# A change to a kernel

A Trainium2 kernel in Tile. Each change is traced through the code before it is run; then its result is given, and at the end why.

## The inputs

From the reference program:

~~~python
D_MODEL = 1024
BATCH = 1
SEQ = 256
DEPTH = 1
MEM_LEN = 256
POOL_WINDOWS = (2, 4, 8, 16)
POOL_GROUPS = 4
POOL_GROUP_DIM = D_MODEL // 8
POOL_DIM = POOL_GROUPS * POOL_GROUP_DIM
MLA_HEADS = 8
QK_NOPE_DIM = 128
QK_ROPE_DIM = 64
V_HEAD_DIM = 128
Q_LORA_RANK = 384
KV_LORA_RANK = 256
MLA_V_DIM = MLA_HEADS * V_HEAD_DIM
ROPE_THETA = 10000.0
Q_BLOCK = 128
XATTN_HEADS = 4
XATTN_HEAD_DIM = 128
XATTN_DIM = XATTN_HEADS * XATTN_HEAD_DIM
N_BRANCHES = 3
IN_SPLIT_SIZES = (POOL_DIM, Q_LORA_RANK, KV_LORA_RANK, QK_ROPE_DIM, XATTN_DIM, N_BRANCHES * D_MODEL)
D_IN = sum(IN_SPLIT_SIZES)
N_GROUPS = 4
EXPERTS_PER_GROUP = 8
N_EXPERTS = N_GROUPS * EXPERTS_PER_GROUP
TOP_K = 2
D_EXPERT = D_MODEL // 4
MOE_BLOCK = 128
RMS_EPS = 1e-6
NEG_INF = -1e30
N_HEADS = 16
HEAD_DIM = D_MODEL // N_HEADS
N_MIXERS = 2
CHUNK = 64
LEFT_CHUNKS = 8
BAND = (LEFT_CHUNKS + 1) * CHUNK
REL_CLIP = 128
N_REL = (CHUNK - 1) + REL_CLIP + 1
N_A_LAYERS = (DEPTH + N_MIXERS - 1) // N_MIXERS
def setup_inputs(seed=0):
    out = dict(first_inputs(seed))
    for name, value in second_inputs(seed + 1).items():
        if name != "x":
            out[name + "_2"] = value
    return out
def setup_inputs(seed=0):
    import zlib
    import numpy as np
    out = dict(_drawn_inputs(seed))
    spreads = {}
    factors = {'gate_b': 3.337,
     'mem_norm_g': 2.777,
     'b_router_group': 8.0,
     'b_router_expert': 2.71,
     'g_post_mix_2': 3.501,
     'g_pre_ffn_2': 3.595,
     'g_post_ffn_2': 4.84}
    for name, (base, spread) in spreads.items():
        noise = np.random.default_rng([zlib.crc32(name.encode()), seed]).standard_normal(out[name].shape)
        drawn = base * np.exp(spread * noise) if base else spread * noise
        out[name] = __import__('jax').numpy.asarray(drawn.astype(out[name].dtype))
    for name, factor in factors.items():
        out[name] = (out[name] * factor).astype(out[name].dtype)
    return out
~~~

## The kernel

This version passes the check below. Parts that the changes do not touch are left out, as marked.

~~~python
import math
from collections import deque
from contextlib import ExitStack
import numpy as np
import concourse.bass as bass
import concourse.tile as tile
from concourse import mybir
from concourse.bass import ds
from concourse._compat import with_exitstack
F32 = mybir.dt.float32
F32R = mybir.dt.float32r
BF = mybir.dt.bfloat16
I32 = mybir.dt.int32
AF = mybir.ActivationFunctionType
OP = mybir.AluOpType
AX = mybir.AxisListType.X
EPS = 1e-6
NEG = -1.0e30
CAP = 32
C_ID, C_IOTA, C_IOT0, C_INVF, C_MASK, C_LST, C_END = 0, 128, 160, 192, 224, 352, 480
GAINS = [("mix_norm_g", 1024), ("q_norm_g", 384), ("kv_norm_g", 256), ("mem_norm_g", 1024),
         ("ffn_norm_g", 1024), ("final_norm_g", 1024), ("g_pre_mix_2", 1024), ("g_post_mix_2", 1024),
         ("g_pre_ffn_2", 1024), ("g_post_ffn_2", 1024), ("b_router_group", 4), ("b_router_expert", 32)]
G_OFF = {}
# ... lines 25 to 28 left out
G_LEN = _o
def _chunk_list():
    r = np.arange
    c = [("kv", "w_in", 0, 8, r(896, 1152)), ("q0", "w_in", 0, 8, r(512, 768)),
# ... lines 33 to 35 left out
         ("uqn0", "w_uq", 0, 3, np.concatenate([h * 192 + r(128) for h in range(0, 4)])),
         ("uqn1", "w_uq", 0, 3, np.concatenate([h * 192 + r(128) for h in range(4, 8)])),
         ("mk0", "w_mem_kv", 0, 8, r(0, 256)), ("mk1", "w_mem_kv", 0, 8, r(256, 512)),
         ("xq0", "w_in", 0, 8, r(1216, 1472)), ("xq1", "w_in", 0, 8, r(1472, 1728)),
         ("u0", "w_in", 0, 8, r(0, 256)), ("u1", "w_in", 0, 8, r(256, 512)),
         ("mv0", "w_mem_kv", 0, 8, r(512, 768)), ("mv1", "w_mem_kv", 0, 8, r(768, 1024))]
    def gate(i, j):
        return [(f"ga{i}_{j}", "w_in", 0, 8, 1728 + i * 1024 + j * 256 + r(256))]
    c += gate(0, 0)
    for i, (n, src, kt) in enumerate((("brp", "w_br_pool", 4), ("brm", "w_br_mla", 8), ("brx", "w_br_mem", 4))):
        for j in range(4):
            if i < 2 or j < 3:
                c += gate(i + (j == 3), (j + 1) % 4)
            c += [(f"{n}{j}", src, 0, kt, j * 256 + r(256))]
# ... lines 50 to 53 left out
    def qkv(n, g):
        return [(f"b{n}{g}", "w_qkv_2", 0, 8, "qkv".index(n) * 1024 + g * 256 + r(256))]
    for g in range(4):
        c += qkv("k", g) + qkv("q", g) + qkv("v", g)
    for g in range(4):
        c += [(f"bo{g}", "w_o_2", g * 256, 2, r(1024))]
    for i in range(12):
        if i < 11:
# ... lines 62 to 76 left out
C_LEN = _o
# ... lines 78 to 82 left out
    c[:, C_LST:C_LST + 128] = i[:, None] < i[None, :]
    c[:, C_IOTA:C_IOTA + 32] = np.arange(1, 33)
    c[:, C_IOT0:C_IOT0 + 32] = np.arange(32)
    c[:, C_INVF:C_INVF + 32] = (1.0 / (10000.0 ** (np.arange(0, 64, 2) / 64.0))).astype(np.float32)
    s = np.arange(256)
    pool = np.zeros((128, 4, 384), np.float32)
    for g, w in enumerate((2, 4, 8, 16)):
        d = s[None, :] - s[:, None]
        a = np.where((d >= 0) & (d < w), 1.0 / np.minimum(s + 1, w)[None, :], 0.0) - (d == 0)
        pool[:, g, :256] = a[:128]
        pool[:, g, 256:] = a[128:, 128:]
    return c, pool.reshape(128, 1536)
def layout(I):
    f = lambda n: np.ascontiguousarray(np.asarray(I[n]))
    W = {n: f(n)[0] for n in ("w_in", "w_uq", "w_uk", "w_uv", "w_mem_kv", "w_br_pool", "w_br_mla", "w_br_mem", "w_out",
                              "w_qkv_2", "w_o_2", "w_gate_2", "w_up_2", "w_down_2")}
    wd = np.empty(C_LEN, np.float32)
    for name, src, k0, kt, cols in CHUNKS:
        o, n, i, m = C_OFF[name]
        a = W[src][k0:k0 + kt * 128][:, cols].reshape(kt, 128, len(cols)).transpose(1, 0, 2)
        wd[o:o + 128 * n * m].reshape(128, m, n)[:, i] = a.reshape(128, n)
    turned = lambda n: np.ascontiguousarray(f(n)[0].reshape(256, 8, 128).transpose(2, 1, 0).reshape(128, 2048))
    c, pool = _constants()
    gb = f("gate_b")[0].reshape(3, 8, 128).transpose(2, 0, 1).reshape(128, 24)
    psc = f("pool_scale")[0].reshape(4, 128).T
    gmx, gme = (f(n)[0].reshape(8, 128).T for n in ("mix_norm_g", "mem_norm_g"))
    q, k = np.arange(128)[:, None], np.arange(128)[None, :]
    rb = f("rel_bias_2")[0]
    diag = rb[:, np.clip(q - k, -63, 128) + 63]
    diag = np.where((q < 64) & (k >= 64), np.float32(NEG), diag)
    off = rb[:, np.clip(q + 128 - k, -63, 128) + 63]
    bias = np.stack([off, diag], axis=2)
    return {
        "x": f("x")[0], "xT": turned("x"), "memT": turned("mem"),
        "pos": np.ascontiguousarray(f("positions")[0].reshape(2, 128).T),
        "wd": wd, "cst": c, "cpool": pool,
        "vecs": np.ascontiguousarray(np.concatenate([gb, psc, gmx, gme], axis=1)),
        "gains": np.concatenate([f(n).reshape(-1) for n, _ in GAINS]),
        "poolw": np.ascontiguousarray(f("pool_w")[0].transpose(1, 0, 2).reshape(128, 512)),
        "wr": np.ascontiguousarray(np.concatenate([f("w_router_group")[0], f("w_router_expert")[0]], axis=1).reshape(128, 288)),
        "bias": np.ascontiguousarray(bias.transpose(1, 0, 2, 3).reshape(128, 4096)),
        "weg": f("w_gate_e")[0], "weu": f("w_up_e")[0], "wed": f("w_down_e")[0],
    }
def body(ctx, tc, I, out, dbg=None, until=None, cfg=None):
    nc = tc.nc
    cfg = dict(dict(ia=0, ip=3, iw=(1, 3), io=2, s8=23, s4=2, s2=3, x1=2, s1=5, sm=16, la=2, la1=4, la2=2, la4=3, e2=2, e4=2, e5=4, laq=1, lq=(0, 1), lak=2, lav=2, warm=14, la3=(4, 5), dm=(17, 16, 12), d0=6, d1=3, d2=13, d3=14, at3=(1,0), db=14, d4=5, wide=2,
                    slow={"fg0", "fu0", "uqn1"}, native=set() | {f"eu{2 * i + 1}" for i in range(16)}), **(cfg or {}))
    dbg = dbg or {}
    SB = ctx.enter_context(tc.tile_pool(name="sb", bufs=1))
    PS = ctx.enter_context(tc.tile_pool(name="ps", bufs=8, space=bass.MemoryType.PSUM))
    ctx.enter_context(tc.manual_schedule())
    cnt = [0]
    def nm(s):
        cnt[0] += 1
        return f"{s}_{cnt[0]}"
    def slots(tag):
        def new(shape, dt=F32, name=tag):
            return SB.tile(shape, dt, tag=tag, bufs=cfg[tag], name=nm(name))
        return new
    s8, s4, s2, s1, sm = (slots(t) for t in ("s8", "s4", "s2", "s1", "sm"))
    def keep(shape, dt=F32, name="k"):
        n = nm(name)
        return SB.tile(shape, dt, tag=n, bufs=1, name=n)
    def bank(shape, dt=F32, name="ps"):
        return PS.tile(shape, dt, tag="ps", bufs=8, name=nm(name))
    def dump(name, t):
        if name in dbg:
            nc.gpsimd.dma_start(dbg[name], t)
    act, dve, pe, pool = nc.scalar, nc.vector, nc.tensor, nc.gpsimd
    def copy(eng, o, i):
        if eng is act:
            act.activation(o, i, AF.Copy)
        else:
            dve.tensor_copy(o, i)
    def split(hi, lo, src):
        act.activation(hi, src, AF.Copy)
        dve.tensor_sub(lo, src, hi.bitcast(F32))
    LAST = {f"ed{e}": None for e in range(28, 32)}
    bias = {}
    def load_bias(g, eng):
        bias[g] = s4([128, 4, 256], name="bias")
        eng.dma_start(bias[g].rearrange("p h k -> p (h k)"), I["bias"][:, 1024 * g:1024 * g + 1024])
    BY_K = {"kv", "q0", "q1", "mv0", "mv1", "u0", "u1", "bv0", "bv1", "bv2", "bv3", "fg0", "fu0"}
    class Stream:
        def __init__(self, items):
            self.items, self.raw, self.parts = items, {}, {}
            self.units, self.first = [], []
            for c, (n, ap, shape) in enumerate(items):
                self.first.append(len(self.units))
                whole = n[0] == "e" or n in cfg["native"] or int(np.prod(shape[1:])) <= 1024
                self.units += [(c, h, 1 if whole else 2) for h in range(1 if whole else 2)]
            self.nl = self.nu = self.i = 0
            self.depth, self.la, self.later = cfg["d0"], cfg["la"], None
        def load(self, pieces=1):
            n, ap, shape = self.items[self.nl]
# ... lines 178 to 197 left out
        def conv(self):
# ... lines 199 to 204 left out
            if nh == 2:
                if n in BY_K:
                    src = src[:, h * kt // 2:(h + 1) * kt // 2]
                else:
                    src = src[:, :, h * (w // kt) // 2:(h + 1) * (w // kt) // 2]
            if n[0] == "e" or n in cfg["native"]:
                self.parts[self.nu] = (src,)
            else:
# ... lines 213 to 215 left out
                act.activation(hi, src, AF.Copy)
                slow = n in cfg["slow"]
                if slow:
                    second = lambda: pool.tensor_tensor(out=lo, in0=src, in1=hi.bitcast(F32), op=OP.subtract)
                else:
                    second = lambda: dve.tensor_sub(lo, src, hi.bitcast(F32))
                if self.later is None or slow:
                    second()
                else:
                    self.later.append(second)
                self.parts[self.nu] = hi, lo
            if h == nh - 1:
                self.raw.pop(c)
            self.nu += 1
            while self.nl < min(c + 1 + self.depth, len(self.items)):
                self.load()
        def upto(self, n):
            while self.nu < min(n, len(self.units)):
                self.conv()
        def early(self, n):
            self.later = later = []
            self.upto(self.first[self.i + n])
            self.later = None
            return lambda: [f() for f in later]
        def halves(self, name):
            assert self.items[self.i][0] == name, (self.items[self.i][0], name)
            u = self.first[self.i]
            for h in range(self.units[u][2]):
                self.upto(u + h + 1 + self.la)
                yield self.parts.pop(u + h)
            self.i += 1
        def next(self, name):
            assert self.items[self.i][0] == name, (self.items[self.i][0], name)
            u = self.first[self.i]
            n = self.units[u][2]
            self.upto(u + n + self.la)
            self.i += 1
            return [self.parts.pop(u + h) for h in range(n)]
    def dense(cs):
        r = []
        for n, _, _, kt, cols in cs:
            o, w, i, m = C_OFF[n]
            r.append((n, I["wd"][o:o + 128 * w * m].rearrange("(p n) -> p n", p=128), (128, kt, len(cols))))
        return r
    def expert(n, e):
        j = 2 if n == "wed" else 8
        return [(f"e{n[2]}{e}", I[n][e].rearrange("(p j) f -> p (j f)", j=j), (128, j, 2048 // j))]
# ... lines 263 to 268 left out
    W = Stream(items)
    def wide_row(name, t, eng):
        o, w = G_OFF[name]
        eng.dma_start(t, bass.AP(tensor=I["gains"].tensor, offset=I["gains"].offset + o, ap=[[0, 128], [1, w]]))
    def gain(name, eng=pool, t=None):
        t = s4([128, G_OFF[name][1]], name="g") if t is None else t
        wide_row(name, t, eng)
        return t
    def rsqrt(m, r=None):
        n = m.shape[-1]
        t, y = sm([128, n]), sm([128, n])
        r = sm([128, n]) if r is None else r
        dve.tensor_scalar(r.bitcast(I32), m.bitcast(I32), -0.5, 0x5F3759DF, op0=OP.mult, op1=OP.add)
        dve.tensor_mul(t, r, r)
        dve.tensor_mul(y, t, m)
        dve.scalar_tensor_tensor(y, y, -10.0 / 3, y, op0=OP.add, op1=OP.mult)
        dve.scalar_tensor_tensor(r, y, 5.0, r, op0=OP.add, op1=OP.mult)
        dve.tensor_mul(t, r, r)
        dve.scalar_tensor_tensor(t, t, -27.0 / 1024, m, op0=OP.mult, op1=OP.mult)
        dve.scalar_tensor_tensor(r, t, 0.5625, r, op0=OP.add, op1=OP.mult)
        return r
    def rstd(ss, d):
        m = sm([128, ss.shape[-1]])
        dve.tensor_scalar(m, ss, 1.0 / d, EPS, op0=OP.mult, op1=OP.add)
        return rsqrt(m)
    def square_sum(src, acc):
        w = src.shape[-1]
        j = s2([128, 1024], BF, name="junk")
        act.activation(j[:, :w], src, AF.Square, accum_out=acc)
    def transposed(src, tt, b, hi, lo, whole=None):
        take_turned(turn(src, b), tt, b, hi, lo, whole)
    def turn(src, b):
        p = bank([128, 4, 128])
        for k in range(4):
            pe.transpose(p[:, k], src[:, (4 * b + k) * 128:(4 * b + k + 1) * 128], ident)
        return p
    def take_turned(p, tt, b, hi, lo, whole=None):
        o = [t[:, 4 * b:4 * b + 4, tt * 128:tt * 128 + 128] for t in (hi, lo, whole) if t is not None]
        if whole is not None:
            copy(act, o[2], p)
            p = o[2]
        split(o[0], o[1], p)
    def pieces(w, n0, n, kt):
        if w[0][0].shape[1] == kt:
            width = w[0][0].shape[2]
            c = slice(n0 % width, n0 % width + n)
            return [tuple(t[:, :, c] for t in w[n0 // width]) + (0,)]
        return [tuple(t[:, :, n0:n0 + n] for t in p) + (i * p[0].shape[1],) for i, p in enumerate(w)]
    def mm_tok(o, x, w, tt, n0=0, first=True, last=True, part="hl"):
        kt = x[0].shape[1]
        xs = slice(tt * 128, tt * 128 + 128)
        ps = pieces(w, n0, o.shape[-1], kt)
        if "h" in part:
            for hi, lo, k0 in ps:
                for k in range(hi.shape[1]):
                    pe.matmul(o, x[0][:, k0 + k, xs], hi[:, k], start=first and k0 + k == 0, stop=False)
                    pe.matmul(o, x[1][:, k0 + k, xs], hi[:, k], start=False, stop=False)
        if "l" in part:
            for hi, lo, k0 in ps:
                for k in range(hi.shape[1]):
                    pe.matmul(o, x[0][:, k0 + k, xs], lo[:, k], start=False, stop=last and k0 + k == kt - 1)
    def mm_col(o, x, w, b):
        kt = x[0].shape[1]
        (hi, lo, _), = pieces(w, b * 128, 128, kt)
        for k in range(kt):
            pe.matmul(o, hi[:, k], x[0][:, k], start=k == 0, stop=False)
            pe.matmul(o, hi[:, k], x[1][:, k], start=False, stop=False)
        for k in range(kt):
            pe.matmul(o, lo[:, k], x[0][:, k], start=False, stop=k == kt - 1)
    def col_chunk(name, x):
        p = bank([128, 2, 256])
        b = 0
        for w in W.halves(name):
            for i in range(w[0].shape[2] // 128):
                mm_col(p[:, b], x, [w], i)
                b += 1
        return p
    def tok_chunk(name, x):
        w = W.next(name)
        p = bank([128, 2, w[0][0].shape[2]])
        for tt in range(2):
            mm_tok(p[:, tt], x, w, tt)
        return p
    def accumulators():
        return [[bank([128, 512], name="acc") for _ in range(2)] for _ in range(2)]
    def k_part(w, acc, x, tt, first, last):
        for n in range(2):
            mm_tok(acc[tt][n], x, w, tt, n * 512, first, last)
    def k_chunk(name, acc, x, first, last):
        for n, w in enumerate(W.halves(name)):
            for tt in range(2):
                mm_tok(acc[tt][n], x, [w], tt, 0, first, last)
    cst, tri = keep([128, C_MASK], name="cst"), s1([128, 2, 128], name="tri")
    vecs = keep([128, 44], name="vecs")
    pos = keep([128, 2], I32, name="pos")
    X, mr = s8([128, 2, 1024], name="x"), s8([128, 8, 256], name="mr")
    g_qkv = s4([128, 640], name="g_qkv")
    g_q, g_kv = g_qkv[:, 0:384], g_qkv[:, 384:640]
    xr = s8([128, 8, 256], name="xr")
# ... lines 368 to 372 left out
    for tt in range(2):
# ... lines 374 to 383 left out
    nc.sync.dma_start(mr.rearrange("p k t -> p (k t)"), I["memT"])
    for _ in range(cfg["d0"] - 6):
        W.load()
    ident = cst[:, C_ID:C_ID + 128]
    mask = tri[:, 0]
    iota1 = cst[:, C_IOTA:C_IOTA + 32]
    def row_factors(r, eng=act):
        p = bank([128, 256])
        for tt in range(2):
            pe.matmul(p[:, tt * 128:tt * 128 + 128], r[:, tt:tt + 1].to_broadcast([128, 128]), ident, start=True, stop=True)
        t = s1([128, 256], name="rows")
        copy(eng, t, p)
        return t
    ss, mx = sm([128, 2]), keep([128, 2], name="mx")
    eps1 = keep([128, 1], name="eps")
    pool.memset(eps1, EPS)
    act.activation(ss[:, 0:1], eps1, AF.Copy)
    t, p = s1([128, 512], BF, name="warm"), bank([128, 512], name="warm")
    dve.memset(t, 1.0)
    for _ in range(cfg["warm"]):
        pe.matmul(p, t[:, 0:128], t, start=True, stop=True)
    p_kv = [bank([128, 256]) for _ in range(2)]
    hT = s8([128, 8, 256], F32R, name="hT"), s8([128, 8, 256], F32R, name="hT")
    W.la = 0
    def x_parts(k0):
        for k in range(k0, k0 + 4):
            g = vecs[:, 28 + k:29 + k]
            act.activation(hT[0][:, k], xr[:, k], AF.Copy, scale=g)
            dve.scalar_tensor_tensor(hT[1][:, k], xr[:, k], g, hT[0][:, k].bitcast(F32), op0=OP.mult, op1=OP.subtract)
    x_parts(0)
    w = W.next("kv")
    x_parts(4)
    for i, (hi, lo) in enumerate(w):
        for b in (hi, lo):
            for k in range(4 * i, 4 * i + 4):
                for a in range(2 if b is hi else 1):
                    for tt in range(2):
                        pe.matmul(p_kv[tt], hT[a][:, k, tt * 128:tt * 128 + 128], b[:, k % 4],
                                  start=(k, a) == (0, 0) and b is hi, stop=k == 7 and b is lo)
    cs = s2([128, 2, 2, 64], name="cs")
    cc, sn = cs[:, 0], cs[:, 1]
    posf = sm([128, 2])
    pool.tensor_copy(posf, pos)
    ang, kq, kh, kl, rr, wrap, part_c = [t[:, i] for t in (s1([128, 4, 2, 32], name="rope") for _ in range(2)) for i in range(4)][:7]
    MAGIC, PI = 12582912.0, 3.1415925
    for tt in range(2):
# ... lines 430 to 449 left out
    pool.tensor_scalar(r2, r2, PI, -PI, op0=OP.min, op1=OP.max)
    ssl, ssq = sm([128, 2]), sm([128, 2, 2])
    w = W.next("q0")
    for tt in range(2):
        square_sum(X[:, tt], ss[:, tt:tt + 1])
    for tt in range(2):
        square_sum(p_kv[tt], ssl[:, tt:tt + 1])
    dve.tensor_scalar(mx, ss, 1.0 / 1024, EPS, op0=OP.mult, op1=OP.add)
    W.la = cfg["la"]
    def latent_rstd(ss, d):
        dve.tensor_scalar(ss, ss, 1.0 / d, None, op0=OP.mult)
        dve.scalar_tensor_tensor(ss, mx, EPS, ss, op0=OP.mult, op1=OP.add)
        return rsqrt(ss)
    rl = latent_rstd(ssl, 256)
    ckv, cq = s2([128, 2, 256], name="ckv"), s4([128, 2, 384], name="cq")
    for tt in range(2):
# ... lines 466 to 468 left out
        for tt in range(2):
# ... lines 470 to 473 left out
    def latent(src, k0, kn, dst):
        p = bank([128, 2, 256])
        for k in range(kn):
            for tt in range(2):
                pe.transpose(p[:, k, tt * 128:tt * 128 + 128], src[:, tt, (k0 + k) * 128:(k0 + k + 1) * 128], ident)
        split(dst[0][:, k0:k0 + kn], dst[1][:, k0:k0 + kn], p[:, :kn])
    W.la = cfg["laq"]
# ... lines 481 to 483 left out
        for tt in range(2):
# ... lines 485 to 489 left out
    for tt in range(2):
# ... lines 491 to 494 left out
    for tt in range(2):
# ... lines 496 to 506 left out
    V = s8([128, 2, 1024], name="v")
    W.la = cfg["lav"]
    w = W.next("uv")
    W.la = cfg["la1"]
    for tt in range(2):
# ... lines 512 to 522 left out
    KVM = s8([128, 2, 1024], name="kvm")
    kmT = KVM[:, 0].rearrange("p (a b) -> p a b", a=4)
    VM = KVM[:, 1].rearrange("p (a b) -> p a b", a=2)
    def memk(i, p):
        dve.tensor_mul(kmT[:, 2 * i:2 * i + 2], p, rm_rows[:, None, :].to_broadcast([128, 2, 256]))
    def memv(i):
        p = tok_chunk(f"mv{i}", memT)
        for tt in range(2):
            act.activation(VM[:, tt, 256 * i:256 * i + 256], p[:, tt], AF.Copy, scale=rm[:, tt:tt + 1])
    def rope(o, src, tt, nh):
        t = s2([128, 8, 64], name="rt")[:, :nh]
        dve.tensor_mul(o, src, cc[:, tt, None, :].to_broadcast([128, nh, 64]))
        dve.tensor_mul(t[:, :, 0:32], src[:, :, 32:64], sn[:, tt, None, 0:32].to_broadcast([128, nh, 32]))
        dve.tensor_mul(t[:, :, 32:64], src[:, :, 0:32], sn[:, tt, None, 32:64].to_broadcast([128, nh, 32]))
        dve.tensor_add(o, o, t)
# ... lines 538 to 553 left out
    for tt in range(2):
# ... lines 555 to 557 left out
    QR = s8([128, 2, 1024], name="qr")
# ... lines 559 to 561 left out
    for tt in range(2):
# ... lines 563 to 571 left out
    W.depth = cfg["d1"]
    qnT = s8([128, 8, 256], name="qnT")
    def uqn(g):
        w = W.next(f"uqn{g}")
        for b in range(2):
            p = bank([128, 2, 256])
            for i in range(2):
                mm_col(p[:, i], cqT, w, 2 * b + i)
            copy(act, qnT[:, 4 * g + 2 * b:4 * g + 2 * b + 2], p)
# ... lines 581 to 584 left out
    for tt in range(2):
# ... lines 586 to 601 left out
    def soft_max(s, nh, scale, src=None):
        src = s if src is None else src
        mx, nx, su, rc = sm([128, 4]), sm([128, 4]), sm([128, 4]), sm([128, 4])
        dve.tensor_reduce(mx[:, :nh], src, axis=AX, op=OP.max)
        dve.tensor_scalar(nx[:, :nh], mx[:, :nh], -scale, None, op0=OP.mult)
        for h in range(nh):
            act.activation(s[:, h], src[:, h], AF.Exp, bias=nx[:, h:h + 1], scale=scale, accum_out=su[:, h:h + 1])
        return s, nh, su, rc
    def soft_div(s, nh, su, rc):
        dve.reciprocal(rc[:, :nh], su[:, :nh])
        for h in range(nh):
            dve.tensor_scalar(s[:, h], s[:, h], rc[:, h:h + 1], None, op0=OP.mult)
    class Heads:
        def __init__(self, g, pairs, score, mask_fn, scale, value, take):
            self.g, self.pairs, self.score, self.mask_fn = g, pairs, score, mask_fn
            self.scale, self.value, self.take = scale, value, take
            self.at = {h: (i, j) for i, hs in enumerate(pairs) for j, h in enumerate(hs)}
        def scores(self):
            self.p1 = [bank([128, 2, 256]) for _ in self.pairs]
            self.p0 = [bank([128, 2, 128]) for _ in self.pairs]
            for p, qt, n in ((self.p1, 1, 256), (self.p0, 0, 128)):
                for j in range(2):
                    for i, hs in enumerate(self.pairs):
                        self.score(p[i][:, j], 4 * self.g + hs[j], qt, n)
            t = s8([128, 3, 512], name="s")
            self.s1 = [t[:, i].rearrange("p (a b) -> p a b", a=2) for i in range(2)]
            self.s0 = t[:, 2].rearrange("p (a b) -> p a b", a=4)
        def soft(self):
            self.st = []
            for i in range(2):
                self.mask_fn(self.s1[i], self.p1[i], [4 * self.g + h for h in self.pairs[i]], 1)
                self.st.append(soft_max(self.s1[i], 2, self.scale))
            for k, hs in enumerate(self.pairs):
                self.mask_fn(self.s0[:, 2 * k:2 * k + 2], self.p0[k], [4 * self.g + h for h in hs], 0)
            self.st.append(soft_max(self.s0, 4, self.scale))
        def div(self):
            for st in self.st:
                soft_div(*st)
        def turn(self):
            self.pt = s8([128, 4, 384], name="pT")
            for h in range(4):
                b, j = self.at[h]
                pt = bank([128, 384])
                pe.transpose(pt[:, 128:256], self.s1[b][:, j, 0:128], ident)
                pe.transpose(pt[:, 256:384], self.s1[b][:, j, 128:256], ident)
                pe.transpose(pt[:, 0:128], self.s0[:, 2 * b + j], ident)
                copy(act if h % 2 else dve, self.pt[:, h], pt)
        def outputs(self):
            for i in range(2):
                po = bank([128, 2, 256])
                for h in (2 * i, 2 * i + 1):
                    self.value(po, 4 * self.g + h, self.pt[:, h])
                self.take(2 * self.g + i, po)
    def score_mla(o, h, qt, n):
        qs = slice(qt * 128, qt * 128 + 128)
        pe.matmul(o, qnT[:, h, qs], knT[:, h, 0:n], start=True, stop=False)
        pe.matmul(o, qrT[:, h // 2, qs], krT[:, h % 2, 0:n], start=False, stop=True)
    def mask_mla(s, p, hs, qt):
        if qt:
            copy(act, s[:, :, 0:128], p[:, :, 0:128])
        k = slice(128 * qt, 128 * qt + 128)
        dve.tensor_add(s[:, :, k], p[:, :, k], mask[:, None, :].to_broadcast([128, 2, 128]))
    def value_mla(po, h, pt):
        o = po[:, h % 2]
        vs = slice(h * 128, h * 128 + 128)
        pe.matmul(o, V[:, 0, vs], pt[:, 0:256], start=True, stop=False)
        pe.matmul(o[:, 128:256], V[:, 1, vs], pt[:, 256:384], start=False, stop=True)
    def take_mla(i, po):
        split(yT["mla"][0][:, 2 * i:2 * i + 2], yT["mla"][1][:, 2 * i:2 * i + 2], po)
    yT = {"mla": tuple(s8([128, 8, 256], F32R, name="mla") for _ in range(2))}
    XU = s8([128, 2, 1024], name="xu")
    xqT = XU[:, 0].rearrange("p (a b) -> p a b", a=4)
    u = XU[:, 1].rearrange("p (a b) -> p a b", a=2)
    def xq(i):
        dve.tensor_mul(xqT[:, 2 * i:2 * i + 2], col_chunk(f"xq{i}", hT), rx_rows[:, None, :].to_broadcast([128, 2, 256]))
    def up(i):
        p = tok_chunk(f"u{i}", hT)
        for tt in range(2):
            act.activation(u[:, tt, 256 * i:256 * i + 256], p[:, tt], AF.Copy, scale=rx[:, tt:tt + 1])
    gate = {}
    def gates(i, j):
        p = col_chunk(f"ga{i}_{j}", hT)
        gate[i, j] = t = s2([128, 2, 256], name="gate")
        dve.tensor_mul(t, p, rx_rows[:, None, :].to_broadcast([128, 2, 256]))
        for b in range(2):
            c = i * 8 + 2 * j + b
            act.activation(t[:, b], t[:, b], AF.Tanh, bias=hb[:, c:c + 1], scale=0.5)
# ... lines 689 to 704 left out
    A = [Heads(g, ((0, 1), (2, 3)), score_mla, mask_mla, 192 ** -0.5, value_mla, take_mla) for g in range(2)]
# ... lines 706 to 766 left out
    W.depth, W.la = cfg["d2"], cfg["la2"]
# ... lines 768 to 786 left out
    BIG = 3.0e38
    L = keep([128, 2, 40], name="L")
# ... lines 789 to 812 left out
    H = s8([128, 2, 1024], name="h2")
    ssx = sm([128, 2, 2])
    XG = [s4([128, 8, 128], name="xg") for _ in range(2)]
# ... lines 816 to 818 left out
    def seed(tt, n):
        acc2.append(bank([128, 512], name="acc"))
        pe.matmul(acc2[-1], ident, X1[:, tt, n * 512:n * 512 + 512], start=True, stop=False)
    def x1(tt, n):
        s = slice(n * 512, n * 512 + 512)
        dve.tensor_add(X1[:, tt, s], X1[:, tt, s], acc[tt][n])
        square_sum(X1[:, tt, s], ssx[:, tt, n:n + 1])
    def turn_x1(tt, b):
        p = bank([128, 4, 128])
        for k in range(4):
            pe.transpose(p[:, k], xj[tt][:, 4 * b + k], ident)
        return p
# ... lines 831 to 847 left out
    p_l = [bank([128, 36], name="logits") for _ in range(2)]
    dump("x1", X1)
    if until == "x1":
        return
    for tt in range(2):
# ... lines 853 to 857 left out
    for tt in range(2):
        act.activation(H[:, tt], X1[:, tt], AF.Copy, scale=r[:, tt:tt + 1])
    for tt in range(2):
        dve.scalar_tensor_tensor(L[:, tt, 0:4], p_l[tt][:, 0:4], r[:, tt:tt + 1], rb[:, 0:4], op0=OP.mult, op1=OP.add)
        dve.scalar_tensor_tensor(L[:, tt, 8:40], p_l[tt][:, 4:36], r[:, tt:tt + 1], rb[:, 4:36], op0=OP.mult, op1=OP.add)
    t = s1([128, 4, 64], name="router")
    em, er, ex = (t[:, i].rearrange("p (a b) -> p a b", a=2) for i in range(3))
    mg, me, eg, pen = (t[:, 3, 16 * i:16 * i + 16].rearrange("p (a b) -> p a b", a=2) for i in range(4))
    pen = pen[:, :, 0:4]
    for tt in range(2):
        dve.max(mg[:, tt], L[:, tt, 0:8])
    dve.tensor_copy(rpg[:, :, 0:1], mg[:, :, 0:1])
    for tt in range(2):
        dve.match_replace(eg[:, tt], rpg[:, tt], L[:, tt, 0:8], BIG)
    dve.tensor_scalar(pen, eg[:, :, 0:4], 0.5 * BIG, NEG, op0=OP.is_lt, op1=OP.mult)
    for tt in range(2):
        dve.tensor_add(em[:, tt].rearrange("p (g e) -> p g e", g=4), L[:, tt, 8:40].rearrange("p (g e) -> p g e", g=4),
                       pen[:, tt, :, None].to_broadcast([128, 4, 8]))
    for tt in range(2):
        dve.max(me[:, tt], em[:, tt])
    dve.tensor_copy(rpe[:, :, 0:2], me[:, :, 0:2])
    for tt in range(2):
        dve.match_replace(er[:, tt], rpe[:, tt], em[:, tt], BIG)
    M = keep([128, 2, 32], BF, name="M")
# ... lines 882 to 892 left out
    OH = {}
    def onehot(q):
        t = s1([128, 2, 4, 32], name="oh")
        for tt in range(2):
            dve.tensor_tensor(out=t[:, tt], in0=rk[:, tt, 4 * q:4 * q + 4, None].to_broadcast([128, 4, 32]),
                              in1=iota1[:, None, :].to_broadcast([128, 4, 32]), op=OP.is_equal)
        OH[q] = t
    onehot(0)
    def gather(q):
        hj = [H[:, tt].rearrange("p (q j) -> p j q", j=8) for tt in range(2)]
        for b in range(2):
            p = bank([128, 4, 128], name="gat")
            for k in range(4):
                for tt in range(2):
                    pe.matmul(p[:, k], hj[tt][:, 4 * b + k], OH[q][:, tt].rearrange("p e s -> p (e s)"), start=tt == 0, stop=tt == 1)
            if b:
                dve.tensor_mul(XG[q % 2][:, 4:8], p, gcol[:, 4:8, None].to_broadcast([128, 4, 128]))
            else:
                for k in range(4):
                    act.activation(XG[q % 2][:, k], p[:, k], AF.Copy, scale=gcol[:, k:k + 1])
    nm1 = sm([128, 2, 2])
    sg, s12 = sm([128, 2]), sm([128, 2])
    dve.tensor_scalar(nm1[:, :, 0], mg[:, :, 0], -1.0, None, op0=OP.mult)
    dve.tensor_scalar(nm1[:, :, 1], me[:, :, 0], -1.0, None, op0=OP.mult)
    jg = sm([128, 4])
    for tt in range(2):
        act.activation(jg, L[:, tt, 0:4], AF.Exp, bias=nm1[:, tt, 0:1], accum_out=sg[:, tt:tt + 1])
# ... lines 920 to 925 left out
    for tt in range(2):
        dve.tensor_scalar(Wt[:, tt], ex[:, tt], s12[:, tt:tt + 1], None, op0=OP.mult)
    dve.scalar_tensor_tensor(Wov, rk, float(CAP), Wt, op0=OP.is_gt, op1=OP.mult)
    most, mosti = sm([128, 1]), keep([128, 1], I32, name="mosti")
    dve.tensor_reduce(most, p_r[:, 2], axis=AX, op=OP.max)
    dve.tensor_copy(mosti, most)
    dump("L", L); dump("Wt", Wt); dump("rk", rk)
    def overflow():
        hT = XG[1]
        a, fw = s1([128, 2, 128], name="fa"), [s2([128, 256], name="fw") for _ in range(2)]
        gb, pw = [bank([128, 128]) for _ in range(2)], bank([128, 512])
        ec, wc, ws = keep([128, 1], name="ec"), sm([128, 1]), keep([128, 32], name="ws")
        for tt in range(2):
            hj = H[:, tt].rearrange("p (q j) -> p j q", j=8)
# ... lines 940 to 964 left out
    def guard():
        rv = nc.values_load(mosti[0:1, 0:1], min_val=0, max_val=256)
        with tc.If(rv > CAP):
            overflow()
    W.la, W.depth = 0, cfg["dm"][0]
    W.upto(W.first[W.i] + 1)
    gather(0)
    PT, G = {}, {}
    def combine_weights(q):
        p = bank([128, 256], name="ptp")
        o = OH.pop(q)
        for tt in range(2):
            t = s1([128, 4, 32], name="ohw")
            pool.tensor_tensor(out=t, in0=o[:, tt], in1=Wt[:, tt, 4 * q:4 * q + 4, None].to_broadcast([128, 4, 32]),
                               op=OP.mult)
            pe.transpose(p[:, tt * 128:tt * 128 + 128], t.rearrange("p e s -> p (e s)"), ident)
        PT[q] = s1([128, 256], name="pt")
        copy(act, PT[q], p)
    def gate_up(q, n, width):
        if n == "g":
            G[q] = bank([128, 2, 256], name="gu")
        for e0 in range(0, 4, width):
            w = {e: W.next(f"e{n}{4 * q + e}")[0][0] for e in range(e0, e0 + width)}
            for k in range(8):
                for e in w:
                    s = slice(32 * e, 32 * e + 32)
                    pe.matmul(G[q][s, int(n == "u")], XG[q % 2][:, k, s], w[e][:, k], start=k == 0, stop=k == 7)
    def act_mul(q):
        g = G.pop(q)
        sl, a = s1([128, 256], name="silu"), s1([128, 2, 128], name="act")
        act.activation(sl, g[:, 0], AF.Silu)
        dve.tensor_mul(a, sl.rearrange("p (q j) -> p j q", j=2), g[:, 1].rearrange("p (q j) -> p j q", j=2))
        return a
    def act_T(q, a):
        t = bank([128, 2, 128], name="aT")
        for j in range(2):
            pe.transpose(t[:, j], a[:, j], ident)
        G[q] = s1([128, 2, 128], name="at")
        copy(act, G[q], t)
    def down(q, w, y, c=0, n=512):
        for j in range(2):
            for e in w:
                s = slice(32 * e, 32 * e + 32)
                pe.matmul(y[s, :n], G[q][:, j, s], w[e][:, j, c:c + n], start=j == 0, stop=j == 1)
    def take_down(q, y, eng, c=0, n=512):
        copy(eng, Y[:, q % 2, c:c + n], y[:, :n])
    def combine(q, c=0, n=512, tts=(0, 1)):
        for tt in tts:
            pe.matmul(acc[tt][c // 512][:, c % 512:c % 512 + n], PT[q][:, tt * 128:tt * 128 + 128], Y[:, q % 2, c:c + n],
                      start=False, stop=q == 7 and (c + n) % 512 == 0)
    for q in range(8):
        W.depth = cfg["dm"][min(q, len(cfg["dm"]) - 1)]
        width = 4 if q < cfg["wide"] else 2
        gate_up(q, "g", width)
        if q < 7:
# ... lines 1020 to 1024 left out
        if q == 5:
            GG = s8([128, 2, 1024], name="gg")
# ... lines 1027 to 1029 left out
        if q == 7:
            W.depth = cfg["d4"]
        a = act_mul(q)
        if q:
# ... lines 1034 to 1047 left out
        else:
            Y = s8([128, 2, 1024], name="Y")
# ... lines 1050 to 1052 left out
        for e0 in range(0, 4, width):
            w = {e: W.next(f"ed{4 * q + e}")[0][0] for e in range(e0, e0 + width)}
            down(q, w, y[0])
            if q < 7:
# ... lines 1057 to 1060 left out
    XF, XP = s8([128, 2, 1024], name="x2g"), s8([128, 2, 1024], name="x2gg")
    sa, sb = sm([128, 2, 2]), sm([128, 2, 2])
    hT = s8([128, 8, 256], F32R, name="hT"), s8([128, 8, 256], F32R, name="hT")
    def xp(tt, n):
        s = slice(n * 512, n * 512 + 512)
        dve.tensor_mul(XP[:, tt, s], acc[tt][n], g_fp[:, s])
    combine(7)
    for tt in range(2):
# ... lines 1069 to 1075 left out
    take_down(7, y, dve, 768, 256)
    pt.append(turn(XP[:, 1], 0))
    hl = [[t[:, 4 * b:4 * b + 4, tt * 128:tt * 128 + 128] for t in hT] for b in range(2) for tt in range(2)]
    for tt in range(2):
# ... lines 1080 to 1082 left out
    for tt in range(2):
# ... lines 1084 to 1086 left out
    for tt in range(2):
# ... lines 1088 to 1090 left out
    for tt in range(2):
        square_sum(acc[tt][1], sa[:, tt, 1:2])
    if "x2" in dbg:
        for tt in range(2):
            for n in range(2):
                t = s2([128, 512], name="dbg")
                copy(act, t, acc[tt][n])
                nc.gpsimd.dma_start(dbg["x2"][:, tt, n * 512:n * 512 + 512], t)
    if until == "x2":
        return
    second_k()
    W.la = cfg["la4"]
    second = W.early(cfg["e2"])
    second()
    for tt in range(2):
# ... lines 1106 to 1109 left out
    def factors_2():
        s, m = sm([128, 2, 2]), sm([128, 2, 2])
        dve.tensor_add(s[:, 0], sa[:, :, 0], sa[:, :, 1])
        dve.tensor_add(s[:, 1], sb[:, :, 0], sb[:, :, 1])
        dve.tensor_scalar(m[:, 0], s[:, 0], 1.0 / 1024, EPS, op0=OP.mult, op1=OP.add)
        dve.tensor_scalar(m[:, 1], s[:, 1], 1.0 / 1024, None, op0=OP.mult)
        dve.scalar_tensor_tensor(m[:, 1], m[:, 0], EPS, m[:, 1], op0=OP.mult, op1=OP.add)
        r = rsqrt(m.rearrange("p a b -> p (a b)"), keep([128, 4], name="r2"))
        r8 = keep([128, 2], name="r8")
        dve.tensor_scalar(r8, r[:, 2:4], 0.125, None, op0=OP.mult)
        return r[:, 0:2], r[:, 2:4], r8
    oT = s8([128, 8, 256], F32R, name="oT"), s8([128, 8, 256], F32R, name="oT")
    KQV = {}
    def proj(n, g):
        if n == "k":
            KQV[g] = s8([128, 3, 2, 256], name="kqv")
        return tok_chunk(f"bv{g}", hT) if n == "v" else col_chunk(f"b{n}{g}", hT)
    def take(n, g, p):
        o = KQV[g][:, "kqv".index(n)]
        if n == "k":
            dve.tensor_mul(o, p, r12_rows[:, None, :].to_broadcast([128, 2, 256]))
        elif n == "q":
            copy(act, o, p)
        else:
            for tt in range(2):
                act.activation(o[:, tt], p[:, tt], AF.Copy, scale=r12[:, tt:tt + 1])
    def score_2(o, h, qt, n):
        b = 64 * (h % 2)
        t, i = KQV[h // 4], (h % 4) // 2
        pe.matmul(o, t[b:b + 64, 1, i, qt * 128:qt * 128 + 128], t[b:b + 64, 0, i, 0:n], start=True, stop=True)
    def mask_2(s, p, hs, qt):
        for i, h in enumerate(hs):
            dve.scalar_tensor_tensor(s[:, i], p[:, i], r8[:, qt:qt + 1], bias[h // 4][:, h % 4, 128 - 128 * qt:256],
                                     op0=OP.mult, op1=OP.add)
    def value_2(po, h, pt):
        b = 64 * (h % 2)
        v = KQV[h // 4][:, 2]
        vs = slice((h % 4) * 64, (h % 4) * 64 + 64)
        o = po[b:b + 64, 0]
        pe.matmul(o, v[:, 0, vs], pt[:, 0:256], start=True, stop=False)
        pe.matmul(o[:, 128:256], v[:, 1, vs], pt[:, 256:384], start=False, stop=True)
    def take_2(i, po):
        split(oT[0][:, i], oT[1][:, i], po[:, 0])
    def wo2(g, tt, w):
        k_part(w, acc2, tuple(t[:, 2 * g:2 * g + 2] for t in oT), tt, g == 0, g == 3)
    A = [Heads(g, ((0, 2), (1, 3)), score_2, mask_2, 1.0, value_2, take_2) for g in range(4)]
    second = W.early(1 + cfg["e2"])
    p = {"k": proj("k", 0)}
    r1, r12, r8 = factors_2()
    second()
    second = W.early(1 + cfg["e2"])
    p["q"] = proj("q", 0)
    r12_rows = row_factors(r12)
    for n in "kq":
        take(n, 0, p[n])
    second()
    take("v", 0, proj("v", 0))
    X3 = XF
    for tt in range(2):
        act.activation(X3[:, tt], XF[:, tt], AF.Copy, scale=r1[:, tt:tt + 1])
    dump("x3", X3)
    for g in range(3):
        A[g].scores()
        A[g].soft()
        if g < 2:
            load_bias(g + 2, act)
        take("k", g + 1, proj("k", g + 1))
        take("q", g + 1, proj("q", g + 1))
        A[g].div()
        take("v", g + 1, proj("v", g + 1))
        A[g].turn()
        A[g].outputs()
    A[3].scores()
    A[3].soft()
    GG = s8([128, 2, 1024], name="gg")
    g_po, g_pf = gain("g_post_mix_2", t=GG[:, 0]), gain("g_pre_ffn_2", t=GG[:, 1])
    acc2 = accumulators()
    for g in range(2):
        w = W.next(f"bo{g}")
        for tt in range(2):
            wo2(g, tt, w)
    A[3].div()
    w = [W.next("bo2")]
    wo2(2, 0, w[0])
    A[3].turn()
    A[3].outputs()
    w.append(W.next("bo3"))
    def square_sums(acc, n, ss=None):
        ss = sm([128, 2]) if ss is None else ss
        square_sum(acc[n], ss[:, n:n + 1])
        return ss
    def post_rstd(ss, eps, r):
        m = sm([128, 1])
        dve.scalar_tensor_tensor(m, ss[:, 0:1], 1.0 / 1024, eps, op0=OP.mult, op1=OP.add)
        dve.scalar_tensor_tensor(m, ss[:, 1:2], 1.0 / 1024, m, op0=OP.mult, op1=OP.add)
        return rsqrt(m, r)
    XP, X4 = s8([128, 2, 1024], name="x4g"), s8([128, 2, 1024], name="x4")
    hT = s8([128, 8, 256], F32R, name="hT"), s8([128, 8, 256], F32R, name="hT")
    r, ss4, m4, r4 = keep([128, 2]), sm([128, 2, 2]), keep([128, 2]), keep([128, 2])
    def x4_mul(tt, n):
        s = slice(n * 512, n * 512 + 512)
        dve.tensor_mul(X4[:, tt, s], acc2[tt][n], g_po[:, s])
    def x4(tt, ss):
        post_rstd(ss, eps1, r[:, tt:tt + 1])
        for n in range(2):
            s = slice(n * 512, n * 512 + 512)
            dve.scalar_tensor_tensor(X4[:, tt, s], X4[:, tt, s], r[:, tt:tt + 1], X3[:, tt, s], op0=OP.mult, op1=OP.add)
            dve.tensor_mul(XP[:, tt, s], X4[:, tt, s], g_pf[:, s])
    def x4_rstd(tt):
        m = m4[:, tt:tt + 1]
        for n in range(2):
            square_sum(X4[:, tt, n * 512:n * 512 + 512], ss4[:, tt, n:n + 1])
        dve.scalar_tensor_tensor(m, ss4[:, tt, 0:1], 1.0 / 1024, eps1, op0=OP.mult, op1=OP.add)
        dve.scalar_tensor_tensor(m, ss4[:, tt, 1:2], 1.0 / 1024, m, op0=OP.mult, op1=OP.add)
        rsqrt(m, r4[:, tt:tt + 1])
    wo2(3, 0, w[1])
    ss = square_sums(acc2[0], 1, square_sums(acc2[0], 0))
    for n in range(2):
        x4_mul(0, n)
    x4(0, ss)
    wo2(2, 1, w[0])
    wo2(3, 1, w[1])
    pt = [turn(XP[:, 0], b) for b in range(2)]
    ss = square_sums(acc2[1], 0)
    for b in range(2):
        x4_mul(1, b)
        take_turned(pt[b], 0, b, *hT)
    x4(1, square_sums(acc2[1], 1, ss))
    second = W.early(cfg["e5"])
    w = [W.next("fg0"), W.next("fu0")]
    pg, pu = bank([128, 2, 256]), bank([128, 2, 256])
    mm_tok(pg[:, 0], hT, w[0], 0)
    mm_tok(pu[:, 0], hT, w[1], 0)
    for b in range(2):
        transposed(XP[:, 1], 1, b, *hT)
    x4_rstd(0)
    mm_tok(pg[:, 1], hT, w[0], 1)
    x4_rstd(1)
    second()
    mm_tok(pu[:, 1], hT, w[1], 1)
    dump("x4", X4)
    g_pf2 = gain("g_post_ffn_2")
    FA = {}
    for i in range(12):
        if i < 11:
            if i % 2 == 0:
                fa = s8([128, 2, 2, 2, 256], F32R, name="fa")
            f = fa[:, i % 2]
            FA[i] = f[:, 0], f[:, 1]
            sg = s2([128, 2, 256], name="sg")
            if i == 0:
                for tt in range(2):
                    act.activation(sg[:, tt], pg[:, tt], AF.Silu, scale=r4[:, tt:tt + 1])
                dve.tensor_mul(sg, sg, pu)
            else:
                pg = col_chunk(f"fg{i}", hT)
                if i == 1:
                    r4_rows = row_factors(r4)
                dve.tensor_mul(sg, pg, r4_rows[:, None, :].to_broadcast([128, 2, 256]))
                act.activation(sg, sg, AF.Silu)
                if i == 1:
                    p = bank([128, 2, 256])
                    for b in range(2):
                        for tt in range(2):
                            pe.transpose(p[:, b, tt * 128:tt * 128 + 128], sg0[:, tt, b * 128:b * 128 + 128], ident)
                    split(*FA[0], p)
                pu = col_chunk(f"fu{i}", hT)
                dve.tensor_mul(sg, sg, pu)
                split(f[:, 0], f[:, 1], sg)
            sg0 = sg
        if i == 0:
            acc3 = accumulators()
        elif i < 10:
            k_chunk(f"fd{i - 1}", acc3, FA.pop(i - 1), i == 1, False)
    O = s8([128, 2, 1024], name="o")
    w = [W.next(f"fd{i}") for i in (9, 10)]
    dve.tensor_scalar(m4, m4, EPS, None, op0=OP.mult)
    for tt in range(2):
        for i in range(2):
            k_part(w[i], acc3, FA[9 + i], tt, False, i == 1)
        ss = square_sums(acc3[tt], 1, square_sums(acc3[tt], 0))
        for n in range(2):
            s = slice(n * 512, n * 512 + 512)
            if (tt, n) == (1, 1):
                act.activation(O[:, tt, s], acc3[tt][n], AF.Copy)
                pool.tensor_tensor(out=O[:, tt, s], in0=O[:, tt, s], in1=g_pf2[:, s], op=OP.mult)
            else:
# ... lines 1297 to 1302 left out
def kernel(**inputs):
# ... lines 1304 to 1307 left out
    I = {n: nc.dram_tensor(f"in_{n}_dram", a.shape, mybir.dt.from_np(a.dtype), kind="ExternalInput").ap()
         for n, a in arrays.items()}
    out = nc.dram_tensor("out_0_dram", (256, 1024), F32, kind="ExternalOutput").ap()
# ... lines 1311 to 1316 left out
~~~

## The check

Each version is built for the chip and then run in the instruction-level simulator with its race detector on. The run must end, and the outputs must be finite and agree with the reference within bounds. A version can fail by a data race, a semaphore race, a deadlock, NaN or inf, wrong values, a read of memory that it has not written, or a refusal by the build. The simulator fills memory that was never written with NaN and refuses most reads of bytes that still belong to an earlier tile. Tile gives a tile its slot at its first write; tiles of one tag take their slots in the order in which the code first writes them, while other ready work may be reordered; a deadlock over slots is found when the kernel is built. The race detector takes semaphore waits and drains, with what follows from them, as order. Queue order serves between TensorE's matmuls and transposes, except in the row-tile case below; on another engine it does not order a compute instruction's write after an earlier compute instruction's read, whatever the distance. It also counts as data races, when nothing orders them, two engines on one PSUM bank and 32-partition quadrant, reads included; two matmuls from different row tiles of one tiling mode into one bank and quadrant; and two Pool instructions in which different Q7 cores both read or both write the same 16 partitions, the cores being counted from each operand's start partition. A wait on an engine's compute instruction covers its earlier compute instructions. Most reads of SBUF or PSUM bytes last written under another tensor's name are refused, padding included.

## Change 1, to the kernel above

~~~diff
--- before.py
+++ after.py
@@ -125,8 +125,8 @@
     }
 def body(ctx, tc, I, out, dbg=None, until=None, cfg=None):
     nc = tc.nc
-    cfg = dict(dict(ia=0, ip=3, iw=(1, 3), io=2, s8=23, s4=2, s2=3, x1=2, s1=5, sm=16, la=2, la1=4, la2=2, la4=3, e2=2, e4=2, e5=4, laq=1, lq=(0, 1), lak=2, lav=2, warm=14, la3=(4, 5), dm=(17, 16, 12), d0=6, d1=3, d2=13, d3=14, at3=(1,0), db=14, d4=5, wide=2,
-                    slow={"fg0", "fu0", "uqn1"}, native=set() | {f"eu{2 * i + 1}" for i in range(16)}), **(cfg or {}))
+    cfg = dict(dict(ia=0, ip=3, iw=(1, 3), io=2, s8=23, s4=2, s2=3, x1=2, s1=5, sm=16, la=2, la1=4, la2=2, la4=3, e2=2, e4=2, e5=4, laq=1, lq=(0, 1), lak=2, lav=2, warm=14, la3=(4, 5), dm=(17, 16, 12), d0=6, d1=3, d2=13, d3=14, at3=(1,0), db=14, d4=5, d5=1, wide=2,
+                    slow={"uqn1"}, native=set() | {f"eu{2 * i + 1}" for i in range(16)}), **(cfg or {}))
     dbg = dbg or {}
     SB = ctx.enter_context(tc.tile_pool(name="sb", bufs=1))
     PS = ctx.enter_context(tc.tile_pool(name="ps", bufs=8, space=bass.MemoryType.PSUM))
@@ -1169,6 +1169,8 @@
         act.activation(X3[:, tt], XF[:, tt], AF.Copy, scale=r1[:, tt:tt + 1])
     dump("x3", X3)
     for g in range(3):
+        if g == 1:
+            W.depth = cfg["d5"]
         A[g].scores()
         A[g].soft()
         if g < 2:
@@ -1181,19 +1183,19 @@
         A[g].outputs()
     A[3].scores()
     A[3].soft()
+    A[3].div()
     GG = s8([128, 2, 1024], name="gg")
     g_po, g_pf = gain("g_post_mix_2", t=GG[:, 0]), gain("g_pre_ffn_2", t=GG[:, 1])
     acc2 = accumulators()
-    for g in range(2):
-        w = W.next(f"bo{g}")
-        for tt in range(2):
-            wo2(g, tt, w)
-    A[3].div()
-    w = [W.next("bo2")]
-    wo2(2, 0, w[0])
+    w = {0: W.next("bo0")}
+    for tt in range(2):
+        wo2(0, tt, w[0])
+    for g in (1, 2):
+        w[g] = W.next(f"bo{g}")
+        wo2(g, 0, w[g])
     A[3].turn()
     A[3].outputs()
-    w.append(W.next("bo3"))
+    w[3] = W.next("bo3")
     def square_sums(acc, n, ss=None):
         ss = sm([128, 2]) if ss is None else ss
         square_sum(acc[n], ss[:, n:n + 1])
@@ -1222,13 +1224,13 @@
         dve.scalar_tensor_tensor(m, ss4[:, tt, 0:1], 1.0 / 1024, eps1, op0=OP.mult, op1=OP.add)
         dve.scalar_tensor_tensor(m, ss4[:, tt, 1:2], 1.0 / 1024, m, op0=OP.mult, op1=OP.add)
         rsqrt(m, r4[:, tt:tt + 1])
-    wo2(3, 0, w[1])
+    wo2(3, 0, w[3])
     ss = square_sums(acc2[0], 1, square_sums(acc2[0], 0))
     for n in range(2):
         x4_mul(0, n)
     x4(0, ss)
-    wo2(2, 1, w[0])
-    wo2(3, 1, w[1])
+    for g in (1, 2, 3):
+        wo2(g, 1, w[g])
     pt = [turn(XP[:, 0], b) for b in range(2)]
     ss = square_sums(acc2[1], 0)
     for b in range(2):
~~~

### Trace

1. Hunks in order.
 - Config: adds `d5=1`; `slow` shrinks from {"fg0", "fu0", "uqn1"} to {"uqn1"}. This affects which engine and which moment writes the `lo` parts of fg0 and fu0 (SBUF).
 - `for g in range(3)`: at `g == 1` sets `W.depth = 1`, the raw prefetch distance (probably tag s8).
 - A[3] block: `A[3].div()` moves ahead of GG and `acc2`; bo0 serves both token halves, bo1 and bo2 only `tt=0`, all kept in dict `w`. PSUM accumulators acc2[tt][n].
 - `wo2(3, 0, w[3])` replaces `w[1]`.
 - The second token half runs `for g in (1, 2, 3): wo2(g, 1, w[g])`.

2. Depth 1: does a conversion ever meet a chunk that is not loaded? `conv` ends with `while self.nl < min(c + 1 + self.depth, len(self.items)): self.load()`. After a unit of chunk c, nl reaches at least c+2, so chunks 0..c+1 have been loaded before chunk c+1 is converted. Chunks already fetched under the greater depth only make the loop idle for a while. The last chunk is bounded by `len(self.items)`. Closed by that `while` line.

3. Accumulation groups in acc2. `wo2` passes `g == 0` as first and `g == 3` as last. For tt=0 the order is g=0, 1, 2, 3; for tt=1 it is g=0, then 1, 2, 3 later. Each acc2[tt][n] is its own [128, 512] fp32 bank, exactly 2 KiB, so one group's start clears no other group's bits; the Trainium skill's PSUM page makes the clearing bank-wide, and the banks differ. Every group starts once and stops once. Sound.

4. PSUM count over A[3].turn and outputs. acc2 holds 4 of 8 banks. `turn` allocates one [128, 384] bank per head and `outputs` one bank per pair; each is evacuated by the copy or split that follows it in code. The old code also held acc2 across these calls. What changed is only that div now comes earlier, and it touches SBUF tiles `s` alone, after their `soft`. No new bank is held.

5. Does any wo2 read oT before it is written? wo2(g) reads `t[:, 2 * g:2 * g + 2]` of oT. g=0, 1, 2 were written by A[0..2].outputs(); g=3 is written by A[3].outputs(), and wo2(3, ...) comes after it in both token halves. Closed by the order `A[3].outputs()` then `w[3] = W.next("bo3")`.

6. SBUF slots: bo1 is held longer, past A[3].turn up to the second-half loop. The allocation in `conv` is left out, so the tag of a hi/lo pair is not known. Taking one 8 KiB s8 slot per half unit: at W.next("bo3") the held parts are bo1, bo2, bo3 (6), lookahead 3 units, about 2 raw tiles; then XF, oT (2), GG, and XP, X4, hT (2) following. That is 6+3+2+4+4 = 19 against `s8=23`. The smaller depth takes away more raw tiles than bo1 adds, and no cycle shows in the printed lines.

7. The removed `slow` entries. In `conv`:
 `if self.later is None or slow: second()`, `else: self.later.append(second)`.
 Inside `early`, `later` is a list, so a slow chunk's `lo` was still written at once (by Pool), while any other chunk's `lo` is put off until the returned function is called. For fg0 and fu0 that exemption is now gone. Question: is any half of fg0 or fu0 converted inside an `early` whose closures run after the matmuls that read it?

8. Which units exist at that place? `W.la = cfg["la4"]` gives 3 and no printed line changes it afterwards. At `W.next("bo3")`: bo3 is [128, 2, 1024], 2048 elements per partition, above 1024, so n=2 and the call is `self.upto(u + 2 + 3)`. The names asserted by later `next` calls fix the order: bo3, fg0, fu0. fg0 and fu0 have 2 halves each (2048 elements each, with 256 columns over kt=8, as pg's [128, 256] per token half shows). The five units are bo3 h0, bo3 h1, fg0 h0, fg0 h1, fu0 h0. `later` is None then, so the `lo` of these is written immediately, now by VectorE. fu0 h1 is not converted.

9. Next in code: `second = W.early(cfg["e5"])`, e5=4. The index i is at fg0, so `self.upto(self.first[self.i + n])` converts up to the fourth chunk on: fu0 h1, then the two following chunks. With `later` a list and fu0 not in `slow`, for fu0 h1 only `act.activation(hi, src, AF.Copy)` is emitted; `dve.tensor_sub(lo, src, hi...)` goes into the list.

10. Then:
 `w = [W.next("fg0"), W.next("fu0")]`
 `mm_tok(pg[:, 0], hT, w[0], 0)`
 `mm_tok(pu[:, 0], hT, w[1], 0)`
 and only after the transposes, x4_rstd(0), the pg[:, 1] product and x4_rstd(1) comes `second()`.
 W.next("fu0") asks for units up to first[fu0]+5, all converted already, and pops the (hi, lo) pairs. It does not run the closures.

11. mm_tok with default `part="hl"`: `pieces` sees w[0][0].shape[1] = 4 (fu0 is in BY_K, halves by k) against kt=8, and returns two pieces with k0=0 and k0=4. The "l" loop runs k=0..3 on fu0 h0's lo, which is written, and then k0+k = 4..7 on fu0 h1's `lo[:, k]`. No instruction ahead of it in the code writes those bytes. First trip k=4 already reads them. Tile orders accesses by the order traced, so it sees a read first and the VectorE subtract later as a write after read; no wait can put the subtract first.

12. Could fg0 have the same trouble? Both its halves were in the five units of step 8, so its lo is in place. And pu[:, 1] is computed after `second()`, so only pu[:, 0] is hit. In the older version fu0 h1 was the case that the `slow` exemption covered.

13. What do the bytes hold? Whether lo shares a tile with hi is in the left-out lines of `conv`. If it does, the slot was taken at hi's write and lo's half still carries an earlier tile's data; if lo is a tile of its own, it is read before it has any first write. Both are reads of unwritten data, ahead of any wrong number reaching an output.

14. Weighing: accumulation, oT order, depth and slots close. The deferred `lo` of fu0 h1, read by `mm_tok(pu[:, 0], hT, w[1], 0)` before `second()`, occurs on every schedule. The forecast is a refused read of bytes never written under that tile; a refusal by the build for the same read is the lesser possibility.

Verdict before the run: it reads memory that it has not written, or goes out of bounds (chance of passing: 4 in 100).

### Result

The version read memory that it had not written, or went out of bounds.

~~~text
RuntimeError: Attempt to read data for sbuf tensor hilo_848_6012 (id: 615) accessed memory that's potentially conflicting with
  - raw_809_5785 (line 140, 
~~~

## Trying a fix

Steps 9 to 11 found it. The tile read, hilo_848_6012 (id 615), is likely the pair of fu0's second half; raw_809_5785, allocated at the message's line 140, is likely the earlier owner of the bytes where the deferred `lo` is missing. Its subtraction must precede `mm_tok(pu[:, 0], ...)`.

~~~diff
--- before.py
+++ after.py
@@ -1242,4 +1242,5 @@
     pg, pu = bank([128, 2, 256]), bank([128, 2, 256])
     mm_tok(pg[:, 0], hT, w[0], 0)
+    second()
     mm_tok(pu[:, 0], hT, w[1], 0)
     for b in range(2):
@@ -1248,5 +1249,4 @@
     mm_tok(pg[:, 1], hT, w[0], 1)
     x4_rstd(1)
-    second()
     mm_tok(pu[:, 1], hT, w[1], 1)
     dump("x4", X4)
~~~

All deferred `lo` writes now precede the first read of fu0, and none is issued twice. No tile or bank is added. The new VectorE-to-TensorE wait could close a slot cycle, but fu0's second half is the first deferred entry, and the later entries wait on ScalarE work already queued ahead of the transposes' splits. The remaining risk is a fault after the point where the simulator stopped, such as one from the smaller depth. Chance of passing: 88 in 100.

The patched version passed the check.

The pass confirms that the early reader was the fault; the patched version was not run on a chip. The patch cures it: each deferred `lo` is now written before `mm_tok(pu[:, 0], hT, w[1], 0)`. It gives up deferring the subtractions past the transposes and `x4_rstd`, those of the two chunks after fu0 included. Keeping "fu0" in `slow` would be another place, at the price of that part of the change. The shared tile stays a guess at left-out lines, marked likely.

## Why change 1 failed

The rule that decides the case is the check's: most reads of bytes that still belong to an earlier tile are refused, this matmul's among them. The order comes from the code, where Tile takes accesses as they are traced, so it cannot put a later subtract ahead of the matmul. Before the change, "fu0" in `slow` made `conv` call `second()` at once, even inside `early`.

A chip would be harmed: the subtract is traced after the matmul, so stale bytes, likely raw weights, would enter pu (not run).

The trace in hindsight. Steps 8 to 11 decided it, and their unit counts hold on a recount. The patched version moved only the call of `second()`, and it passed.

Step 4 is false in "it touches SBUF tiles `s` alone": `soft_div` also reads `su` and writes `rc`, both tag sm. It is also false in "What changed is only that div now comes earlier": bo1's second-half product moved behind `A[3].outputs()` (bo2's already stood there), and bo2's first-half product now runs before bo1's second-half product.

Step 6's 19 slots rest on an assumed tag for the pair. Step 13 left open whether `lo` shares a tile with `hi`; the message's hilo and raw names make the shared tile likely. No second fault showed.

To carry over. When a chunk loses an exemption from deferred writes, count which of its units the deferring call converts, and check that the deferred closures are called before the first instruction that reads their output.
